# A change to a kernel

A Trainium2 kernel in raw Bass. Each change is traced through the code before it is run; then its result is given, and at the end why.

## The inputs

From the reference program:

~~~python
D_MODEL = 1024
BATCH = 1
SEQ = 2048
DEPTH = 2
DEC_BATCH = 1
DEC_SEQ = 64
PAST_LEN = 2048
CHUNK = 64
N_A_LAYERS = DEPTH // 2
N_B_LAYERS = DEPTH - N_A_LAYERS
D_RNN = D_MODEL
GATE_BLOCK = 256
N_GATE_BLOCKS = D_RNN // GATE_BLOCK
CONV_W = 4
LRU_C = 8.0
HEAD_DIM = 64
N_HEADS = D_MODEL // HEAD_DIM
N_KV = 2
GROUP = N_HEADS // N_KV
WINDOW = 128
WIN_CHUNKS = WINDOW // CHUNK
EPS = 1e-6
NEG = -1e30
kernel_name = "yoco_rglru_swa_sink_stream_step"
_drawn_inputs = setup_inputs
def setup_inputs(seed: int = 0) -> dict:
    key = jax.random.key(seed)
    ks = jax.random.split(key, 32)
    f32 = jnp.float32
    nrm = lambda k, shape, scale: jax.random.normal(k, shape, f32) * scale
    u = jax.random.uniform(ks[14], (N_A_LAYERS, D_RNN), f32, 0.9, 0.999)
    return {
        "x_prompt": nrm(ks[0], (BATCH, SEQ, D_MODEL), 1.0),
        "x_sample": nrm(ks[1], (DEC_BATCH, DEC_SEQ, D_MODEL), 1.0),
        "state_conv": nrm(ks[2], (N_A_LAYERS, DEC_BATCH, CONV_W - 1, D_RNN), 1.0),
        "state_rglru": nrm(ks[3], (N_A_LAYERS, DEC_BATCH, D_RNN), 0.5),
        "cache_k_win": nrm(ks[4], (DEC_BATCH, WINDOW, N_KV, HEAD_DIM), 1.0),
        "cache_v_win": nrm(ks[5], (DEC_BATCH, WINDOW, N_KV, HEAD_DIM), 1.0),
        "norm_a": 1.0 + nrm(ks[6], (N_A_LAYERS, D_MODEL), 0.02),
        "w_in_a": nrm(ks[7], (N_A_LAYERS, D_MODEL, 2 * D_RNN), D_MODEL ** -0.5),
        "conv_w": nrm(ks[8], (N_A_LAYERS, CONV_W, D_RNN), CONV_W ** -0.5),
        "conv_b": nrm(ks[9], (N_A_LAYERS, D_RNN), 0.02),
        "w_gate_x": nrm(ks[10], (N_A_LAYERS, N_GATE_BLOCKS, GATE_BLOCK, GATE_BLOCK), GATE_BLOCK ** -0.5),
        "b_gate_x": nrm(ks[11], (N_A_LAYERS, D_RNN), 0.02),
        "w_gate_a": nrm(ks[12], (N_A_LAYERS, N_GATE_BLOCKS, GATE_BLOCK, GATE_BLOCK), GATE_BLOCK ** -0.5),
        "b_gate_a": nrm(ks[13], (N_A_LAYERS, D_RNN), 0.02),
        "lru_lambda": jnp.log(u) - jnp.log1p(-u),
        "w_out_a": nrm(ks[15], (N_A_LAYERS, D_RNN, D_MODEL), D_RNN ** -0.5),
        "norm_kv": 1.0 + nrm(ks[16], (D_MODEL,), 0.02),
        "w_kv": nrm(ks[17], (D_MODEL, 2 * N_KV * HEAD_DIM), D_MODEL ** -0.5),
        "k_norm": 1.0 + nrm(ks[18], (HEAD_DIM,), 0.02),
        "norm_b": 1.0 + nrm(ks[19], (N_B_LAYERS, D_MODEL), 0.02),
        "w_in_b": nrm(ks[20], (N_B_LAYERS, D_MODEL, 2 * N_HEADS * HEAD_DIM), D_MODEL ** -0.5),
        "q_norm": 1.0 + nrm(ks[21], (N_B_LAYERS, HEAD_DIM), 0.02),
        "sinks": nrm(ks[22], (N_B_LAYERS, N_HEADS), 0.5),
        "w_out_b": nrm(ks[23], (N_B_LAYERS, N_HEADS * HEAD_DIM, D_MODEL), (N_HEADS * HEAD_DIM) ** -0.5),
    }
def setup_inputs(seed=0):
    import zlib
    import numpy as np
    out = dict(_drawn_inputs(seed))
    spreads = {}
    factors = {'b_gate_x': 7.186,
     'b_gate_a': 8.0,
     'norm_kv': 2.853,
     'k_norm': 2.835,
     'norm_b': 8.0,
     'q_norm': 8.0,
     'sinks': 8.0}
    for name, (base, spread) in spreads.items():
        noise = np.random.default_rng([zlib.crc32(name.encode()), seed]).standard_normal(out[name].shape)
        drawn = base * np.exp(spread * noise) if base else spread * noise
        out[name] = __import__('jax').numpy.asarray(drawn.astype(out[name].dtype))
    for name, factor in factors.items():
        out[name] = (out[name] * factor).astype(out[name].dtype)
    return out
~~~

## The kernel

This version passes the check below. Parts that the changes do not touch are left out, as marked.

~~~python
from contextlib import ExitStack
import concourse.bass as bass
from concourse import mybir
from concourse.alu_op_type import AluOpType as ALU
F32 = mybir.dt.float32
F32R = mybir.dt.float32r
ACT = mybir.ActivationFunctionType
AX = mybir.AxisListType
P = 128
D = 1024
NB = D // P
SAMPLE = 64
PROMPT = 2048
TOTAL = SAMPLE + PROMPT
WINDOW = 128
CHUNK = 64
HEAD = 64
# ... lines 18 to 20 left out
PT = 352
PN = TOTAL // PT
RT = 264
RN = TOTAL // RT
AT = 256
AN = PROMPT // AT
# ... lines 27 to 42 left out
def run_steps(eng, first, end, last, body):
# ... lines 44 to 48 left out
    for s in range(end, last):
# ... lines 50 to 54 left out
def build(nc, A):
    stack = ExitStack()
    with stack:
        def sem(name):
            return stack.enter_context(nc.semaphore(name))
# ... lines 60 to 71 left out
        ident = sb("ident", [P, P])
# ... lines 73 to 85 left out
        banks = [stack.enter_context(nc.psum_tensor(f"bank{i}", [P, 512], F32)) for i in range(4, 8)]
        s_banks = stack.enter_context(nc.psum_tensor("s_banks", [P, 4, 512], F32))
        bank = [s_banks[:, i, :] for i in range(4)] + [b[:, :] for b in banks]
# ... lines 89 to 111 left out
        def project_memory(tag, heads):
            with ExitStack() as own:
# ... lines 114 to 116 left out
                m.banks = [bank[(0 if heads else 4) + i] for i in range(4)]
                m.sum_bank = bank[4 if heads else 0]
# ... lines 119 to 143 left out
            m.evacuated = sem(f"{tag}_evacuated")
# ... lines 145 to 218 left out
        b1 = project_memory("b1", True)
        b1.first_weights, b1.next_units = False, 8
        b1.source, b1.dst, b1.unit, b1.gain = A["x1"], (A["qn"], A["sgb"]), U_B1, G_B
        mid.close()
        with ExitStack() as own:
            b = tensors(own)
            m = Parts()
            m.y_hi = [b(f"m_y_hi{i}", [P, NB, AT + SAMPLE], F32R) for i in range(2)]
            m.y_lo = [b(f"m_y_lo{i}", [P, NB, AT + SAMPLE], F32R) for i in range(2)]
            m.xres = b("m_xres", [P, 2, AT + SAMPLE])
            m.out = b("m_out", [P, 2, AT + SAMPLE])
            m.pt_a = b("m_pt_a", [P, 512])
            m.nmax = b("m_nmax", [P, 2, 4])
            m.nm = b("m_nm", [P, 2, 4])
            m.sm = b("m_sm", [P, 2, 4])
            m.es = b("m_es", [P, 2, 4])
            m.den = b("m_den", [P, 2, 4])
            m.dsum = b("m_dsum", [P, 2, 4])
            m.rden = b("m_rden", [P, 2, 4])
            used = (4 * NB + 4) * (AT + SAMPLE) + 512 + 7 * 8
            b("m_gap", [P, 2 * SLOTS_B * D - used])
# ... lines 240 to 249 stand in the diff
        m.xres_loaded, m.stored = sems("m_xres_loaded", 2), sems("m_stored", 2)
        m.k_scaled = sem("m_k_scaled")
        m.s_done = sem("m_s_done")
        m.max_done = sem("m_max_done")
        m.nm_done = sem("m_nm_done")
        m.sm_done = sem("m_sm_done")
        m.exp_done = sem("m_exp_done")
        m.es_done = sem("m_es_done")
        m.dsum_done = sem("m_dsum_done")
        m.rden_done = sem("m_rden_done")
        m.p_done = sem("m_p_done")
        m.t_done = sem("m_t_done")
        m.pta_done = sem("m_pta_done")
        m.ptb_done = sem("m_ptb_done")
        m.pv_done = sem("m_pv_done")
        m.y_done = sem("m_y_done")
        m.y_high = sem("m_y_high")
        m.y_low = sem("m_y_low")
        m.vt_done = sem("m_vt_done")
        m.va_done = sem("m_va_done")
        m.vb_done = sem("m_vb_done")
        m.out_done = sem("m_out_done")
        m.added = sem("m_added")
        m.p_zero = sem("m_p_zero")
        m.v_zero = sem("m_v_zero")
        three = ((0, 0), (0, 1), (1, 0))
        def nothing(s, j):
            pass
        def load_input(eng, m, s, blk):
            nx = m.x.shape[1]
            need(eng, m.x_lo, NB * s + blk + 1 - nx)
            need(eng, m.sq_done, NB * s + blk + 1 - nx)
            eng.dma_start(m.x[:, blk % nx, :], m.source.rearrange("(b p) t -> p b t", p=P)[:, blk, cols(s * PT, PT)])\
               .then_inc(m.x_loaded[blk % nx], 16)
        def high_input(eng, m, s, par, blk):
            nx, n = m.x.shape[1], NB * s + blk
            eng.wait_ge(m.x_loaded[blk % nx], 16 * ((NB // nx) * s + blk // nx + 1))
            if blk == 0:
                need(eng, m.proj_done, 2 * NB * (s - 1))
            nc.scalar.activation(m.hi[par][:, blk, :], m.x[:, blk % nx, :], ACT.Copy,
                                 scale=vec[:, m.gain, blk:blk + 1]).then_inc(m.x_hi, 1)
            need(eng, m.sq_added, n)
            nc.scalar.activation(m.sq[:, 0, :], m.x[:, blk % nx, :], ACT.Square).then_inc(m.sq_done, 1)
        def low_input(eng, m, s, par, blk):
            nx, n = m.x.shape[1], NB * s + blk
            eng.wait_ge(m.x_hi, n + 1)
            nc.vector.scalar_tensor_tensor(out=m.lo[par][:, blk, :], in0=m.x[:, blk % nx, :],
                                           scalar=vec[:, m.gain, blk:blk + 1], in1=m.hi[par][:, blk, :].bitcast(F32),
                                           op0=ALU.mult, op1=ALU.subtract).then_inc(m.x_lo, 1)
# ... lines 299 to 306 left out
        def run_project(eng, m, body):
# ... lines 308 to 310 left out
            with eng.Fori(0, (PN - 2) // 2) as i:
                body(i * 2 + 2, 0)
                body(i * 2 + 3, 1)
            body(PN, PN % 2)
        def project_sync(eng, m, starts):
            def body(s, par):
                for j in range(2 * NB):
                    if isinstance(s, int) and s == PN and j in starts:
                        starts[j]()
                    if known(s, 0, PN - 1) and j < NB:
                        load_input(eng, m, s, j)
                    if known(s, 1, PN):
# ... lines 323 to 333 left out
            for stored in m.stored:
                eng.wait_ge(stored, 16 * PN * NB // 2)
        def project_scalar(eng, m, after):
            def body(s, par):
                t = s - 1
                if known(s, 1, PN):
                    eng.wait_ge(m.ms_done, t + 1)
                    need(eng, m.evacuated, 2 * NB * t)
                    nc.scalar.activation(m.std[:, :], m.sum_bank[:, 0:PT], ACT.Sqrt, scale=1.0 / D,
                                         bias=eps[:, 0:1]).then_inc(m.std_done, 1)
                for j in range(2 * NB):
                    if known(s, 1, PN):
                        if m.heads and j < NB:
                            eng.wait_ge(m.evacuated, 2 * NB * t + j + 1)
# ... lines 348 to 355 left out
                    if known(s, 1, PN):
                        if m.heads and 2 <= j < NB + 2:
# ... lines 358 to 360 left out
                            nc.scalar.activation(m.qstd[:, :], bank[5 + q % 2][:, 0:PT], ACT.Sqrt,
                                                 scale=1.0 / HEAD, bias=eps[:, 0:1]).then_inc(m.qstd_done, 1)
                        if j >= NB:
                            eng.wait_ge(m.evacuated, 2 * NB * t + j + 1)
# ... lines 365 to 373 left out
        def decays(eng):
# ... lines 375 to 383 left out
            step(nc.vector.tensor_tensor(z, e, tmp, ALU.mult))
            step(nc.vector.tensor_tensor(z2, z, z, ALU.mult))
            step(nc.vector.memset(acc, 1.0 / (2 * LW_TERMS + 1)))
            for k in range(LW_TERMS - 1, -1, -1):
                step(nc.vector.tensor_tensor(acc, acc, z2, ALU.mult))
                step(nc.vector.tensor_scalar(acc, acc, 1.0 / (2 * k + 1), None, ALU.add))
            step(nc.vector.tensor_tensor(acc, acc, z, ALU.mult))
            step(nc.vector.tensor_scalar(tmp, vec[:, LAM, :], -1.0, 0.0, ALU.mult, ALU.max))
            step(nc.vector.scalar_tensor_tensor(out=tmp, in0=acc, scalar=2.0, in1=tmp, op0=ALU.mult, op1=ALU.add))
            nc.vector.tensor_scalar(neg_decay[:, :], tmp, -4.0, None, ALU.mult)
            nc.vector.tensor_scalar(decay[:, :], tmp, 4.0, None, ALU.mult).then_inc(lw_step, 1)
        def project_vector(eng, m, after):
            def norm_head(t, q):
# ... lines 397 to 400 left out
                nc.vector.tensor_tensor(m.out[:, place(q), :], m.q[:, q % 4, :], m.qstd[:, :], ALU.mult)\
# ... lines 402 to 412 left out
            def body(s, par):
                t = s - 1
                if known(s, 1, PN):
                    eng.wait_ge(m.std_done, t + 1)
                    nc.vector.reciprocal(m.std[:, :], m.std[:, :]).then_inc(m.rstd_done, 1)
                for j in range(2 * NB):
                    if known(s, 1, PN):
# ... lines 420 to 434 left out
                        nc.vector.tensor_tensor(dst, m.banks[j % 4][:, 0:PT], m.std[:, :], ALU.mult)\
                          .then_inc(m.evacuated, 1)
# ... lines 437 to 439 left out
            def branch(s, t, j):
# ... lines 441 to 444 left out
                for w0, o, width in parts:
                    op = nc.vector.tensor_tensor(m.xb[:, q, w0 + HALO:w0 + HALO + width], m.banks[j % 4][:, o:o + width],
                                                 m.std[:, o:o + width], ALU.mult)
                op.then_inc(m.evacuated, 1)
# ... lines 449 to 455 left out
                eng.wait_ge(m.evacuated, 2 * NB * t + j + 1)
                need(eng, m.stored[place(j)], stored_before(t, j))
                base = 6 * j if first else 3 * NB + 3 * n
                for tap in range(CONV):
                    if tap:
                        eng.wait_ge(m.conv_step, base + len(parts) * tap)
                    for w0, o, width in parts:
                        x = m.xb[:, q, w0 + tap:w0 + tap + width]
                        out = m.out[:, place(j), o:o + width]
                        if tap == 0:
                            op = nc.vector.tensor_scalar(out, x, vec[:, CW, j:j + 1], vec[:, CB, j:j + 1],
                                                         ALU.mult, ALU.add)
                        else:
                            op = nc.vector.scalar_tensor_tensor(out=out, in0=x, scalar=vec[:, CW + tap, j:j + 1],
                                                                in1=out, op0=ALU.mult, op1=ALU.add)
# ... lines 471 to 480 left out
        def project_tensor(eng, m, after):
            def head_sum(t, q):
                eng.wait_ge(m.q2_done, NB * t + q + 1)
                need(eng, m.qstd_done, NB * t + q - 1)
                nc.tensor.matmul(bank[5 + q % 2][:, 0:PT], head_ones[:, :], m.q2[:, q % 2, :], start=True, stop=True)\
                  .then_inc(m.qms_done, 1)
            def body(s, par):
                if not known(s, 1, PN):
                    return
                t, tp = s - 1, 1 - par
                for j in range(2 * NB):
                    eng.wait_ge(w_split, m.unit + j + 1)
                    need(eng, m.evacuated, 2 * NB * t + j - 3)
                    w = slot_of(m.unit + j)
                    for n, (kt, (pw, px)) in enumerate((kt, q) for kt in range(NB) for q in three):
# ... lines 496 to 498 left out
                        mm = nc.tensor.matmul(m.banks[j % 4][:, 0:PT], w[pw][:, kt * P:(kt + 1) * P], x[:, kt, :],
                                              start=(n == 0), stop=(n == 3 * NB - 1))
                    mm.then_inc(m.proj_done, 1)
# ... lines 502 to 517 left out
        def slot_of(u):
# ... lines 519 to 522 left out
            return slot(SLOTS_IN_B[u - U_B1], b1.extra) if u < U_OUT_B else slot(SLOTS_OUT_B[u - U_OUT_B])
        def high_part(eng, u, freed=None, count=0):
# ... lines 525 to 527 left out
            nc.scalar.activation(slot_of(u)[0], raw[:, u % 2, :], ACT.Copy).then_inc(w_high, 1)
# ... lines 529 to 542 left out
        def input_place(s, j):
            blk = j if isinstance(s, int) and s == 0 else j - 3
            return blk if known(s, 0, PN - 1) and 0 <= blk < NB else None
        def project_unit(m, s, j):
# ... lines 547 to 554 left out
            if s == PN and j:
                last_use = SLOTS_IN_B if m.heads else list(range(2 * NB))
                for k in range(m.next_units):
                    if j == last_use.index(SLOTS_OUT_B[k] if m.heads else k) + 1:
                        return m.unit + 2 * NB + k, m.proj_done, 2 * NB * (PN - 1) + j
            return None
        def recurrent_units(s, g):
# ... lines 562 to 566 left out
            if (s, g) in own:
                return [(U_GATE + own[s, g], a1.proj_done, 2 * NB * PN)]
# ... lines 569 to 584 left out
        EARLY = {(PN, 9): 0, (PN, 13): 1}
        def run_recurrent(eng, turn, last, after=None):
# ... lines 587 to 592 left out
            run_steps(eng, 2, RN - 2, last, body)
# ... lines 594 to 604 left out
        def recurrent_sync(eng):
# ... lines 606 to 624 left out
            def body(s, par):
                for g in range(NG):
# ... lines 627 to 652 left out
                    if isinstance(s, int) and (s, g) == (RN, 2):
# ... lines 654 to 656 left out
                        for blk in range(4):
                            load_input(eng, b1, 0, blk)
                    for blk in {(RN, 3): (4,), (RN + 1, 0): (5, 6), (RN + 1, 1): (7,)}.get((s, g), ()) \
                            if isinstance(s, int) else ():
                        load_input(eng, b1, 0, blk)
            def start():
                eng.wait_ge(a1.proj_done, 2 * NB * (PN - 1))
# ... lines 664 to 667 left out
            def start_gates():
                eng.wait_ge(a1.ms_done, PN)
                eng.wait_ge(a1.halo_set, NB * PN)
# ... lines 671 to 687 left out
        def recurrent_vector(eng):
# ... lines 689 to 693 left out
            def one_minus(s, par, g):
                n, q = NG * s + g, g % 2
                eng.wait_ge(r.a2_done, n + 1)
                nc.vector.scalar_tensor_tensor(out=r.th[:, q, :, :], in0=r.tr[:, q, :, :], scalar=1.0,
                                               in1=r.th[:, q, :, :], op0=ALU.add, op1=ALU.mult).then_inc(r.m2_done, 1)
            def gated_input(s, par, g):
                n, q = NG * s + g, g % 2
                eng.wait_ge(r.gates_read, 4 * n + 4)
                nc.vector.scalar_tensor_tensor(out=r.ti[:, q, :, :], in0=r.ti[:, q, :, :], scalar=1.0,
                                               in1=r.xc[:, g, :, :], op0=ALU.add, op1=ALU.mult).then_inc(r.ix_done, 1)
            def scan(s, par, g):
# ... lines 705 to 708 left out
                for blk in range(2):
                    c = 2 * g + blk
                    if first:
                        nc.vector.tensor_tensor_scan(r.th[:, q, blk, 0:SAMPLE], r.a[:, q, blk, 0:SAMPLE],
                                                     r.ti[:, q, blk, 0:SAMPLE], vec[:, H0, c:c + 1],
                                                     ALU.mult, ALU.add)
                        i = nc.vector.tensor_tensor_scan(r.th[:, q, blk, SAMPLE:RT], r.a[:, q, blk, SAMPLE:RT],
                                                         r.ti[:, q, blk, SAMPLE:RT], 0.0, ALU.mult, ALU.add)
                    else:
                        i = nc.vector.tensor_tensor_scan(r.th[:, q, blk, :], r.a[:, q, blk, :], r.ti[:, q, blk, :],
                                                         h_last[:, c:c + 1], ALU.mult, ALU.add)
# ... lines 720 to 729 left out
            def residual(pair, q):
# ... lines 731 to 734 left out
                nc.vector.tensor_tensor(r.x1[:, q, :], bank[4 + q][:, 0:RT], r.x1[:, q, :], ALU.add)\
# ... lines 736 to 738 left out
                nc.vector.tensor_scalar(r.x1_hi[:, q, :], r.x1[:, q, :], vec[:, G_KV, blk:blk + 1], None, ALU.mult)\
                  .then_inc(r.x1_high, 1)
                need(eng, r.sq_added, mth - 1)
                nc.vector.tensor_tensor(r.sq[:, q, :], r.x1[:, q, :], r.x1[:, q, :], ALU.mult).then_inc(r.sq_done, 1)
                eng.wait_ge(r.x1_high, mth + 1)
                nc.vector.scalar_tensor_tensor(out=r.x1_lo[:, q, :], in0=r.x1[:, q, :],
                                               scalar=vec[:, G_KV, blk:blk + 1], in1=r.x1_hi[:, q, :].bitcast(F32),
                                               op0=ALU.mult, op1=ALU.subtract).then_inc(r.x1_low, 1)
# ... lines 747 to 756 left out
            def tail_read(t):
# ... lines 758 to 763 left out
                nc.vector.tensor_tensor(r.k[:, :], bank[6][:, 0:RT], r.rstd[:, :], ALU.mult).then_inc(r.kv_read, 1)
                need(eng, r.v_stored, 16 * t)
                nc.vector.tensor_tensor(r.v[:, :], bank[7][:, 0:RT], r.rstd[:, :], ALU.mult).then_inc(r.kv_read, 1)
                eng.wait_ge(r.kv_read, 2 * t + 1)
                need(eng, r.kms_done, t)
                nc.vector.tensor_tensor(r.k2[:, :], r.k[:, :], r.k[:, :], ALU.mult).then_inc(r.k2_done, 1)
            def tail_norm(t):
# ... lines 771 to 773 left out
                nc.vector.scalar_tensor_tensor(out=r.k[:, :], in0=r.k[:, :], scalar=vec[:, KN, 0:1], in1=r.std[:, :],
                                               op0=ALU.mult, op1=ALU.mult).then_inc(r.k_done, 1)
# ... lines 776 to 799 left out
            def after_project(s, j):
                if isinstance(s, int) and (s, j) == (PN, NB):
                    decays(eng)
                if isinstance(s, int) and (s, j) in ((PN, 7), (PN, 12)):
                    turn(0, 0, 0 if j == 7 else 1)
            def after_slot(s, g):
                for blk in queries_inputs(s, g):
                    low_input(eng, b1, 0, 0, blk)
# ... lines 808 to 810 left out
        def recurrent_scalar(eng):
# ... lines 812 to 815 left out
            def gates(s, g):
                n, q = NG * s + g, g % 2
                need(eng, r.scan_done, 2 * (n - 1))
                for mat, dst in enumerate((r.ti, r.tr)):
                    for blk in range(2):
                        c = 2 * g + blk
                        eng.wait_ge(r.gates_done, 4 * n + 2 * mat + blk + 1)
                        nc.scalar.activation(dst[:, q, blk, :], bank[2 * mat + blk][:, 0:RT], ACT.Tanh, scale=0.5,
# ... lines 824 to 836 left out
            def turn(s, par, g):
# ... lines 838 to 842 left out
                if known(s, 2, RN + 1) and g == 2:
                    eng.wait_ge(r.ms_done, t + 1)
                    need(eng, r.k_done, t)
                    nc.scalar.activation(r.std[:, :], bank[5][:, 0:RT], ACT.Sqrt, scale=1.0 / D,
                                         bias=eps[:, 0:1]).then_inc(r.std_done, 1)
                if known(s, 2, RN + 1) and g == 3:
                    eng.wait_ge(r.rstd_done, t + 1)
                    eng.wait_ge(r.kms_done, t + 1)
                    nc.scalar.activation(r.std[:, :], bank[5][:, 0:RT], ACT.Sqrt, scale=1.0 / HEAD,
# ... lines 852 to 859 left out
            def after_slot(s, g):
                for blk in queries_inputs(s, g):
                    high_input(eng, b1, 0, 0, blk)
            project_scalar(eng, a1, after_project)
            run_recurrent(eng, turn, RN + 2, after_slot)
        def recurrent_gpsimd(eng):
# ... lines 866 to 871 left out
            def output(s, par, g):
# ... lines 873 to 875 left out
                nc.gpsimd.tensor_tensor(r.th[:, q, :, :], r.th[:, q, :, :], r.sg[:, q, :, :], ALU.mult)\
# ... lines 877 to 881 left out
            def scan_input(s, par, g):
# ... lines 883 to 885 left out
                nc.gpsimd.tensor_tensor(r.ti[:, q, :, :], r.ti[:, q, :, :], r.th[:, q, :, :], ALU.mult)\
# ... lines 887 to 906 left out
        def recurrent_tensor(eng):
            def gates(s, g):
# ... lines 909 to 912 left out
                for mat in range(2):
                    for ob in range(2):
                        need(eng, r.gates_read, 4 * (n - 1) + 2 * mat + ob + 1)
                        for i, (kt, (pw, px)) in enumerate((kt, c) for kt in range(2) for c in three):
                            at = (mat * 2 + kt) * 2 * P + ob * P
                            mm = nc.tensor.matmul(bank[2 * mat + ob][:, 0:RT], w[pw][:, at:at + P],
                                                  x[px][:, q, kt, :], start=(i == 0), stop=(i == 5))
                        mm.then_inc(r.gates_done, 1)
            def kv(t, blk):
# ... lines 922 to 926 left out
                for o in range(2):
                    w = slot(UNITS_GATE + o)
                    for i, (pw, px) in enumerate(three):
                        mm = nc.tensor.matmul(bank[6 + o][:, 0:RT], w[pw][:, blk * P:(blk + 1) * P],
                                              (r.x1_hi, r.x1_lo)[px][:, blk % 2, :],
                                              start=(blk == 0 and i == 0), stop=(blk == NB - 1 and i == 2))
                mm.then_inc(r.kv_mm, 1)
            def out(t, tp, blk):
# ... lines 935 to 944 left out
                for i, (kt, (pw, px)) in enumerate((kt, c) for kt in range(NB) for c in three):
                    mm = nc.tensor.matmul(bank[4 + blk % 2][:, 0:RT], w[pw][:, kt * P:(kt + 1) * P],
                                          (r.y_hi, r.y_lo)[px][tp][:, kt, :], start=(i == 0), stop=(i == 3 * NB - 1))
                mm.then_inc(r.out_done, 1)
            def token_sum(t):
                eng.wait_ge(r.sq_added, NB * (t + 1))
                eng.wait_ge(r.resid_done, NB * (t + 1))
                nc.tensor.matmul(bank[5][:, 0:RT], ones[:, :], r.acc[:, :], start=True, stop=True)\
                  .then_inc(r.ms_done, 1)
            def key_sum(t, last):
                eng.wait_ge(r.k2_done, t + 1)
                if not last:
                    eng.wait_ge(r.resid_done, NB * (t + 1) + 2)
                nc.tensor.matmul(bank[5][:, 0:RT], head_ones[:, :], r.k2[:, :], start=True, stop=True)\
                  .then_inc(r.kms_done, 1)
            def turn(s, par, g):
                pair, tail = back_pair(s, g), known(s, 2, RN + 1)
                if isinstance(s, int) and (s, g) == (0, 0):
                    eng.wait_ge(a1.std_done, PN)
                if isinstance(s, int) and (s, g) == (1, 2):
                    eng.wait_ge(a1.evacuated, 2 * NB * PN)
# ... lines 966 to 989 left out
            project_tensor(eng, b1, after_queries)
        q_src = A["qn"].rearrange("(b p) t -> p b t", p=P)
        sgb_src = A["sgb"].rearrange("(b p) t -> p b t", p=P)
        k_src = A["k"].rearrange("(n d) t -> d n t", d=HEAD)
        k0_src = A["k0"].rearrange("(n d) t -> d n t", d=HEAD)
# ... lines 995 to 1006 left out
        def out_bank(ts, blk):
            return bank[6] if isinstance(ts, int) and ts == AN and blk % 2 else bank[7]
# ... lines 1009 to 1012 left out
        def attention_sync(eng):
            def tile(s, par, parts=range(4)):
                done = m.tile_loaded[par]
                if isinstance(s, int) and s == 0:
                    eng.dma_start(m.q[0][:, 0, :, :], q_src[:, :, 0:SAMPLE]).then_inc(done, 16)
                    for e in range(2):
                        half = m.k[0][e * HEAD:(e + 1) * HEAD, :, :]
                        eng.dma_start(half[:, :, 0:WINDOW], k0_src).then_inc(done, 16)
                        eng.dma_start(half[:, :, WINDOW:WINDOW + SAMPLE], k_src[:, :, 0:SAMPLE]).then_inc(done, 16)
                    eng.dma_start(m.vt[0][:, 0:WINDOW], A["v0"]).then_inc(done, 16)
                    eng.dma_start(m.vt[0][:, WINDOW:WINDOW + SAMPLE], A["v"][:, 0:SAMPLE]).then_inc(done, 16)
                    return
                at = (s - 1) * AT + SAMPLE
# ... lines 1026 to 1028 left out
                w0, width = (WINDOW, AT) if first else (0, WINDOW + AT)
                for part in parts:
                    if part == 0:
                        for e in range(2):
                            eng.dma_start(m.k[par][e * HEAD:(e + 1) * HEAD, :, w0:w0 + width],
                                          k_src[:, :, cols(at - WINDOW + w0, width)]).then_inc(done, 16)
                    if part == 1:
                        eng.dma_start(m.vt[par][:, w0:w0 + width], A["v"][:, cols(at - WINDOW + w0, width)])\
                           .then_inc(done, 16)
                    for j in ((), (0,), (1, 2), (3,))[part]:
                        eng.dma_start(m.q[par][:, j, :, :], q_src[:, :, cols(at + j * CHUNK, CHUNK)])\
                           .then_inc(done, 16)
            def tile_gate(s, par):
                if isinstance(s, int) and s == 0:
                    eng.dma_start(m.sg[0][:, :, 0:SAMPLE], sgb_src[:, :, 0:SAMPLE]).then_inc(m.sg_loaded[0], 16)
                else:
                    eng.dma_start(m.sg[par][:, :, :], sgb_src[:, :, cols((s - 1) * AT + SAMPLE, AT)])\
                       .then_inc(m.sg_loaded[par], 16)
            def start():
                eng.wait_ge(b1.proj_done, 2 * NB * (PN - 1))
                eng.wait_ge(b1.x_lo, NB * PN)
                eng.wait_ge(b1.sq_done, NB * PN)
                for stored in b1.stored:
# ... lines 1052 to 1063 left out
            def load_residual(ts, blk):
                nth = NB * (ts - 1) + blk
                need(eng, m.added, nth - 1)
                eng.dma_start(m.xres[:, blk % 2, 0:AT], x1_dst[:, blk, cols((ts - 1) * AT + SAMPLE, AT)])\
                   .then_inc(m.xres_loaded[blk % 2], 16)
            project_sync(eng, b1, {0: start})
            eng.wait_ge(b1.proj_done, 2 * NB * PN)
# ... lines 1071 to 1075 left out
            for blk in range(NB):
                need(eng, m.added, NB * (AN - 1) + blk - 1)
                eng.dma_start(m.xres[:, blk % 2, 0:AT], x1_dst[:, blk, TOTAL - AT:TOTAL])\
                   .then_inc(m.xres_loaded[blk % 2], 16)
                eng.dma_start(m.xres[:, blk % 2, AT:AT + SAMPLE], x1_dst[:, blk, 0:SAMPLE])\
# ... lines 1081 to 1093 left out
        def valid(s, i):
            return WINDOW - CHUNK * (i // 2) if isinstance(s, int) and s == 1 and i < 4 else 0
        def attention_tensor(eng):
            def scores(s, par, i):
                u, (j, n) = unit_of(s, i), divmod(i, 2)
                if i == 0:
                    eng.wait_ge(m.k_scaled, s + 1)
                need(eng, m.exp_done, 4 * (u - 1))
                v0 = valid(s, i)
                for e in range(2):
                    rows = slice(e * HEAD, (e + 1) * HEAD)
                    for bp in range(2):
                        blk = 4 * n + 2 * bp
                        mm = nc.tensor.matmul(s_banks[:, 2 * (i % 2) + e, bp * 192 + v0:(bp + 1) * 192],
                                              m.q[par][rows, j, blk:blk + 2, :].rearrange("p b t -> p (b t)"),
                                              m.k[par][rows, n, j * CHUNK + v0:j * CHUNK + 192],
                                              start=True, stop=True, skip_group_check=True)
                mm.then_inc(m.s_done, 1)
            def transpose_p(s, par, i):
                u = unit_of(s, i)
                eng.wait_ge(m.p_done, u + 1)
                need(eng, m.pta_done, u)
                need(eng, m.ptb_done, u)
                if i == 0:
                    eng.wait_ge(m.va_done, s + 1)
# ... lines 1119 to 1126 stand in the diff
                need(eng, m.pta_done, before)
                need(eng, m.ptb_done, before)
                loaded(eng, s, par)
                if isinstance(s, int) and s == 1:
                    eng.wait_ge(m.v_zero, 1)
                pairs = 2 if isinstance(s, int) and s == 0 else 5
# ... lines 1133 to 1139 stand in the diff
                eng.wait_ge(m.pta_done, u + 1)
                eng.wait_ge(m.ptb_done, u + 1)
                eng.wait_ge(m.va_done, s + 1)
# ... lines 1143 to 1154 stand in the diff
                last = isinstance(ts, int) and ts == AN
                eng.wait_ge(w_split, U_OUT_B + blk + 1)
                eng.wait_ge(m.y_low, 2 + 8 * ts)
                need(eng, m.added, nth - 1 if last and blk else nth)
                w = slot_of(U_OUT_B + blk)
                for n, (kt, (pw, px)) in enumerate((kt, c) for kt in range(NB) for c in three):
                    mm = nc.tensor.matmul(out_bank(ts, blk)[:, 0:width], w[pw][:, kt * P:(kt + 1) * P],
                                          (m.y_hi, m.y_lo)[px][tp][:, kt, 0:width], start=(n == 0),
                                          stop=(n == 3 * NB - 1))
                mm.then_inc(m.out_done, 1)
            def body(s, par):
                for i in range(units(s)):
                    one, two, ob = lagged_unit(s, par, i, 1), lagged_unit(s, par, i, 2), out_block(s, i)
                    scores(s, par, i)
                    if two:
                        values(*two)
                    if one:
                        transpose_p(*one)
                    if ob:
                        output(ob[0], par if i < 2 else 1 - par, ob[1], AT)
                    if i == 0:
                        transpose_v(s, par)
            eng.wait_ge(b1.evacuated, 2 * NB * PN)
            run_attention(eng, body)
            s, par = LAST, LAST % 2
            for i in range(2):
# ... lines 1181 to 1183 left out
                output(s - 2, par, NB - 2 + i, AT)
            for blk in range(NB):
                output(s - 1, 1 - par, blk, AT + SAMPLE)
        def attention_vector(eng):
            def scale_keys(s, par):
                loaded(eng, s, par)
                w0, w1 = (0, WINDOW + SAMPLE) if isinstance(s, int) and s == 0 else (0, WINDOW + AT)
                if isinstance(s, int) and s == 1:
                    w0 = WINDOW
                nc.vector.tensor_scalar(m.k[par][:, :, w0:w1], m.k[par][:, :, w0:w1], kq_scale[:, 0:1], None,
                                        ALU.mult).then_inc(m.k_scaled, 1)
            def maximum(s, par, i):
                u, q, n = unit_of(s, i), i % 2, i % 2
                v0 = valid(s, i)
                if v0 and i < 2:
                    eng.wait_ge(m.t_done, u - 1)
                    nc.vector.memset(m.p[:, q, :, 0:WINDOW], 0.0).then_inc(m.p_zero, 1)
                eng.wait_ge(m.s_done, u + 1)
                pair = s_banks[:, 2 * q:2 * q + 2, 0:384].rearrange("p e (b k) -> p e b k", b=2)
                nc.vector.tensor_reduce(m.nmax[:, q, :].rearrange("p (e b) -> p e b", e=2), pair[:, :, :, v0:192],
                                        AX.X, ALU.max, negate=True).then_inc(m.max_done, 1)
                eng.wait_ge(m.max_done, u + 1)
                need(eng, m.exp_done, 4 * (u - 1))
                nc.vector.tensor_tensor(m.nm[:, q, :], m.nmax[:, q, :], neg_sink[:, 4 * n:4 * n + 4], ALU.min)\
                  .then_inc(m.nm_done, 1)
                eng.wait_ge(m.nm_done, u + 1)
                need(eng, m.es_done, u - 1)
                nc.vector.tensor_tensor(m.sm[:, q, :], m.nm[:, q, :], sink[:, 4 * n:4 * n + 4], ALU.add)\
                  .then_inc(m.sm_done, 1)
            def normalise(s, par, i):
                u, q = unit_of(s, i), i % 2
                eng.wait_ge(m.exp_done, 4 * u + 4)
                eng.wait_ge(m.es_done, u + 1)
                nc.vector.tensor_tensor(m.dsum[:, q, :], m.den[:, q, :], m.es[:, q, :], ALU.add).then_inc(m.dsum_done, 1)
                eng.wait_ge(m.dsum_done, u + 1)
                nc.vector.reciprocal(m.rden[:, q, :], m.dsum[:, q, :]).then_inc(m.rden_done, 1)
                eng.wait_ge(m.rden_done, u + 1)
                for k in range(4):
                    op = nc.vector.tensor_scalar(m.p[:, q, k, :], m.p[:, q, k, :], m.rden[:, q, k:k + 1], None, ALU.mult)
                op.then_inc(m.p_done, 1)
            def read_pt_b(s, i):
# ... lines 1225 to 1235 stand in the diff
                need(eng, m.y_low, u - 1)
                eng.wait_ge(m.sg_loaded[par], s * 8 + (16 if par == 0 else 8))
                c0 = j * CHUNK
                nc.vector.tensor_tensor(m.y[:, q, :, :], bank[6][:, 0:AT].rearrange("p (b t) -> p b t", b=4),
                                        m.sg[par][:, 4 * n:4 * n + 4, c0:c0 + CHUNK], ALU.mult).then_inc(m.y_done, 1)
                eng.wait_ge(m.y_done, u + 1)
                dst = y_part(m.y_hi, s, par, i)
                nc.vector.tensor_copy(dst, m.y[:, q, :, :]).then_inc(m.y_high, 1)
            def add(ts, blk, width):
                nth, q = NB * (ts - 1) + blk, blk % 2
                eng.wait_ge(m.out_done, nth + 1)
                eng.wait_ge(m.xres_loaded[q], residual_count(ts, blk))
                each = 2 if isinstance(ts, int) and ts == AN else 1
                need(eng, m.stored[q], 16 * (4 * (ts - 1) + each * (blk // 2)))
                nc.vector.tensor_tensor(m.out[:, q, 0:width], out_bank(ts, blk)[:, 0:width], m.xres[:, q, 0:width], ALU.add)\
                  .then_inc(m.added, 1)
            def body(s, par):
                for i in range(units(s)):
                    one, two, ob = lagged_unit(s, par, i, 1), lagged_unit(s, par, i, 2), out_block(s, i)
# ... lines 1255 to 1260 left out
                    if ob:
                        add(ob[0], ob[1], AT)
# ... lines 1263 to 1266 left out
            def after_project(s, j):
                if isinstance(s, int) and (s, j) == (PN, 12):
                    loaded(eng, 1, 1)
                    nc.vector.memset(m.vt[1][:, 0:WINDOW], 0.0).then_inc(m.v_zero, 1)
                    scale_keys(0, 0)
            project_vector(eng, b1, after_project)
# ... lines 1273 to 1277 left out
            add(s - 2, NB - 2, AT)
            gate(*one)
            add(s - 2, NB - 1, AT)
            for blk in range(NB):
                add(s - 1, blk, AT + SAMPLE)
        def y_part(parts, s, par, i):
            j, n = divmod(i, 2)
            if isinstance(s, int) and s == 0:
                return parts[AN % 2][:, 4 * n:4 * n + 4, AT:AT + SAMPLE]
            return parts[par][:, 4 * n:4 * n + 4, j * CHUNK:(j + 1) * CHUNK]
# ... lines 1288 to 1291 left out
        def attention_scalar(eng):
            def store(ts, blk, width):
                nth = NB * (ts - 1) + blk
                eng.wait_ge(m.added, nth + 1)
                eng.dma_start(y_dst[:, blk, cols((ts - 1) * AT + SAMPLE, AT)], m.out[:, blk % 2, 0:AT])\
                   .then_inc(m.stored[blk % 2], 16)
                if width > AT:
                    eng.dma_start(y_dst[:, blk, 0:SAMPLE], m.out[:, blk % 2, AT:width]).then_inc(m.stored[blk % 2], 16)
            def exps(s, i):
                u, q = unit_of(s, i), i % 2
                v0 = valid(s, i)
                eng.wait_ge(m.nm_done, u + 1)
                need(eng, m.t_done, u - 1)
                if v0 and i < 2:
                    eng.wait_ge(m.p_zero, i + 1)
                for e in range(2):
                    for bp in range(2):
                        k = 2 * e + bp
                        nc.scalar.activation(m.p[:, q, k, v0:192],
                                             s_banks[:, 2 * q + e, bp * 192 + v0:(bp + 1) * 192], ACT.Exp,
                                             bias=m.nm[:, q, k:k + 1], accum_out=m.den[:, q, k:k + 1])\
                          .then_inc(m.exp_done, 1)
                eng.wait_ge(m.sm_done, u + 1)
                nc.scalar.activation(m.es[:, q, :], m.sm[:, q, :], ACT.Exp).then_inc(m.es_done, 1)
            def read_pt_a(s, i):
                u = unit_of(s, i)
                eng.wait_ge(m.t_done, u + 1)
                need(eng, m.pv_done, u)
                nc.scalar.activation(m.pt_a[:, :], bank[4][:, :], ACT.Copy).then_inc(m.pta_done, 1)
            def read_v(s, par):
                n = 1 if isinstance(s, int) and s == 0 else 4
                eng.wait_ge(m.vt_done, s + 1)
                nc.scalar.activation(m.v[par][:, 0:n, :], bank[4][:, 0:n * P].rearrange("p (a b) -> p a b", a=n),
                                     ACT.Copy).then_inc(m.va_done, 1)
            def body(s, par):
                for i in range(units(s)):
                    one = lagged_unit(s, par, i, 1)
                    exps(s, i)
                    if one:
                        read_pt_a(one[0], one[2])
                    ob = out_block(s, i)
                    if ob:
                        store(ob[0], ob[1], AT)
                    if i == 0:
                        read_v(s, par)
            run_attention(eng, body)
            s, par = LAST, LAST % 2
            one = lagged_unit(s, par, 0, 1)
            read_pt_a(one[0], one[2])
            store(s - 2, NB - 2, AT)
            store(s - 2, NB - 1, AT)
            for blk in range(NB):
                store(s - 1, blk, AT + SAMPLE)
        def attention_gpsimd(eng):
            def low(s, par, i):
                u, q = unit_of(s, i), i % 2
                eng.wait_ge(m.y_high, u + 1)
                nc.gpsimd.tensor_tensor(y_part(m.y_lo, s, par, i), m.y[:, q, :, :],
                                        y_part(m.y_hi, s, par, i).bitcast(F32), ALU.subtract).then_inc(m.y_low, 1)
            run_attention(eng, lambda s, par: [low(s, par, i) for i in range(units(s))])
        block = stack.enter_context(nc.Block())
        @block.sync
        def _(eng):
            nc.disable_value_cache = True
            eng.dma_start(vec[:, :, :], A["vec"]).then_inc(const_loaded, 16)
            eng.dma_start(sink[:, :], A["sinks"]).then_inc(const_loaded, 16)
            eng.dma_start(halo[:, :, :], conv0).then_inc(const_loaded, 16)
            recurrent_sync(eng)
            eng.dma_start(A["k_prompt"], A["k"][:, TOTAL - WINDOW:TOTAL]).then_inc(misc_stored, 16)
            eng.dma_start(A["v_prompt"], A["v"][:, TOTAL - WINDOW:TOTAL]).then_inc(misc_stored, 16)
            eng.dma_start(A["k_sample"][:, 0:WINDOW - SAMPLE], A["k0"][:, SAMPLE:WINDOW]).then_inc(misc_stored, 16)
            eng.dma_start(A["k_sample"][:, WINDOW - SAMPLE:WINDOW], A["k"][:, 0:SAMPLE]).then_inc(misc_stored, 16)
            eng.dma_start(A["v_sample"][:, 0:WINDOW - SAMPLE], A["v0"][:, SAMPLE:WINDOW]).then_inc(misc_stored, 16)
            eng.dma_start(A["v_sample"][:, WINDOW - SAMPLE:WINDOW], A["v"][:, 0:SAMPLE]).then_inc(misc_stored, 16)
            attention_sync(eng)
            nc.disable_value_cache = False
        @block.gpsimd
        def _(eng):
            load_unit(eng, 0)
            load_unit(eng, 1)
            nc.gpsimd.memset(ident[:, :], 0.0).then_inc(const_pool, 1)
            eng.wait_ge(const_pool, 1)
            nc.gpsimd.affine_select(out=ident[:, :], in_=ident[:, :], compare_op=ALU.not_equal, fill=1.0, base=0,
# ... lines 1375 to 1379 left out
        def _(eng):
# ... lines 1381 to 1386 left out
            project_scalar(eng, b1, nothing)
            attention_scalar(eng)
        @block.vector
        def _(eng):
# ... lines 1391 to 1394 left out
            for e in range(2):
                nc.vector.memset(head_ones[e * HEAD:(e + 1) * HEAD, e * HEAD:(e + 1) * HEAD], 1.0)\
                  .then_inc(const_made, 1)
            eng.wait_ge(const_loaded, 16 * N_CONST)
            nc.vector.tensor_scalar(neg_sink[:, :], sink[:, :], -1.0, None, ALU.mult).then_inc(const_made, 1)
            nc.vector.tensor_scalar(kq_scale[:, :], vec[:, QN, 0:1], HEAD ** -0.5, None, ALU.mult)\
              .then_inc(const_made, 1)
            nc.vector.tensor_scalar(half_bias[:, :, :], vec[:, B_X:B_A + 1, :], 0.5, None, ALU.mult)\
# ... lines 1403 to 1411 left out
INPUTS = {"xT": (D, TOTAL), "conv0": (D, HALO), "k0": (P, WINDOW), "v0": (P, WINDOW),
          "weights": (UNITS, P, D), "vec": (P, 16, NB), "sinks": (P, 8)}
OUTPUTS = {"yT": (D, TOTAL), "conv_prompt": (D, HALO), "conv_sample": (D, HALO), "h_prompt": (P, NB),
           "h_sample": (P, NB), "k_prompt": (P, WINDOW), "v_prompt": (P, WINDOW), "k_sample": (P, WINDOW),
           "v_sample": (P, WINDOW)}
SCRATCH = {"xc": (D, TOTAL), "sga": (D, TOTAL), "x1": (D, TOTAL), "qn": (D, TOTAL), "sgb": (D, TOTAL),
           "k": (P, TOTAL), "v": (P, TOTAL)}
def layout(inputs):
# ... lines 1420 to 1437 left out
    return {
        "xT": np.ascontiguousarray(np.concatenate([g["x_sample"][0], g["x_prompt"][0]], 0).T),
        "conv0": np.ascontiguousarray(g["state_conv"][0, 0].T),
        "k0": np.ascontiguousarray(g["cache_k_win"][0].reshape(WINDOW, P).T),
        "v0": np.ascontiguousarray(g["cache_v_win"][0].reshape(WINDOW, P).T),
        "weights": np.ascontiguousarray(weights),
        "vec": np.ascontiguousarray(vec),
        "sinks": np.ascontiguousarray(np.repeat(sinks, HEAD, 0)),
# ... lines 1446 to 1452 left out
def kernel(**inputs):
# ... lines 1454 to 1462 left out
    def rows(a):
# ... lines 1464 to 1466 left out
    def window(a):
        return np.ascontiguousarray(a.T).reshape(1, WINDOW, 2, HEAD)
    return (y[None, SAMPLE:], y[None, :SAMPLE], rows(o["conv_prompt"]), state(o["h_prompt"]),
            window(o["k_prompt"]), window(o["v_prompt"]), rows(o["conv_sample"]), state(o["h_sample"]),
            window(o["k_sample"]), window(o["v_sample"]))
~~~

## The check

Each version is built for the chip and then run in the instruction-level simulator with its race detector on. The run must end, and the outputs must be finite and agree with the reference within bounds. A version can fail by a data race, a semaphore race, a deadlock, NaN or inf, wrong values, a read of memory that it has not written, or a refusal by the build. The simulator fills memory that was never written with NaN and refuses most reads of bytes that still belong to an earlier tile. The race detector takes semaphore waits and drains, with what follows from them, as order. Queue order serves between TensorE's matmuls and transposes, except in the row-tile case below; on another engine it does not order a compute instruction's write after an earlier compute instruction's read, whatever the distance. It also counts as data races, when nothing orders them, two engines on one PSUM bank and 32-partition quadrant, reads included; two matmuls from different row tiles of one tiling mode into one bank and quadrant; and two Pool instructions in which different Q7 cores both read or both write the same 16 partitions, the cores being counted from each operand's start partition. A wait on an engine's compute instruction covers its earlier compute instructions. Most reads of SBUF or PSUM bytes last written under another tensor's name are refused, padding included.

## Change 1, to the kernel above

~~~diff
--- before.py
+++ after.py
@@ -240,10 +240,10 @@
             m.q = [b(f"m_q{i}", [P, AT // CHUNK, NB, CHUNK]) for i in range(2)]
             m.k = [b(f"m_k{i}", [P, 2, WINDOW + AT]) for i in range(2)]
             m.vt = [b(f"m_vt{i}", [P, WINDOW + AT]) for i in range(2)]
-            m.v = [b(f"m_v{i}", [P, 5, P]) for i in range(2)]
+            m.v = [b(f"m_v{i}", [P, 6, P]) for i in range(2)]
             m.p = b("m_p", [P, 2, 4, 192])
             m.sg = [b(f"m_sg{i}", [P, NB, AT]) for i in range(2)]
-            m.pt_b = b("m_pt_b", [P, 512])
+            m.pt_b = b("m_pt_b", [P, 256])
             m.y = b("m_y", [P, 2, 4, CHUNK])
         m.sg_loaded = sems("m_sg_loaded", 2)
         m.tile_loaded = sems("m_tile_loaded", 2)
@@ -1119,8 +1119,9 @@
                     eng.wait_ge(m.vb_done, s + 1)
                 for k in range(4):
                     nc.tensor.transpose(bank[4][:, k * P:(k + 1) * P], m.p[:, i % 2, k, 0:P], ident[:, :])
-                for k in range(4):
-                    mm = nc.tensor.transpose(bank[5][:, k * P:(k + 1) * P], m.p[:, i % 2, k, CHUNK:192], ident[:, :])
+                for e in range(2):
+                    last = m.p[:, i % 2, 2 * e:2 * e + 2, WINDOW:WINDOW + CHUNK]
+                    mm = nc.tensor.transpose(bank[5][:, e * P:(e + 1) * P], last, ident[:, :])
                 mm.then_inc(m.t_done, 1)
             def transpose_v(s, par):
                 before = unit_of(s, 0)
@@ -1133,7 +1134,8 @@
                 for k in range(min(pairs, 4)):
                     nc.tensor.transpose(bank[4][:, k * P:(k + 1) * P], m.vt[par][:, k * CHUNK:k * CHUNK + P], ident[:, :])
                 k = pairs - 1
-                nc.tensor.transpose(bank[5][:, 0:P], m.vt[par][:, k * CHUNK:k * CHUNK + P], ident[:, :])\
+                nc.tensor.transpose(bank[5][:, 0:P], m.vt[par][:, k * CHUNK:k * CHUNK + P], ident[:, :])
+                nc.tensor.transpose(bank[5][0:HEAD, P:2 * P], m.vt[par][:, pairs * CHUNK:(pairs + 1) * CHUNK], ident[:, :])\
                   .then_inc(m.vt_done, 1)
             def values(s, par, i):
                 u, (j, n) = unit_of(s, i), divmod(i, 2)
@@ -1143,12 +1145,15 @@
                 eng.wait_ge(m.vb_done, s + 1)
                 need(eng, m.y_done, u)
                 for e in range(2):
-                    out = bank[6][e * HEAD:(e + 1) * HEAD, 0:AT]
-                    nc.tensor.matmul(out, m.v[par][:, j, n * HEAD:(n + 1) * HEAD], m.pt_a[:, e * AT:(e + 1) * AT],
-                                     start=True, stop=False, skip_group_check=True)
-                    mm = nc.tensor.matmul(out, m.v[par][HEAD:P, j + 1, n * HEAD:(n + 1) * HEAD],
-                                          m.pt_b[HEAD:P, e * AT:(e + 1) * AT], start=False, stop=True,
-                                          skip_group_check=True)
+                    nc.tensor.matmul(bank[6][e * HEAD:(e + 1) * HEAD, 0:AT], m.v[par][:, j, n * HEAD:(n + 1) * HEAD],
+                                     m.pt_a[:, e * AT:(e + 1) * AT], start=True, stop=False, skip_group_check=True)
+                for bp in range(2):
+                    rows = slice(bp * HEAD, (bp + 1) * HEAD)
+                    for e in range(2):
+                        mm = nc.tensor.matmul(bank[6][e * HEAD:(e + 1) * HEAD, bp * P:(bp + 1) * P],
+                                              m.v[par][rows, j + 2 - bp, n * HEAD:(n + 1) * HEAD],
+                                              m.pt_b[rows, e * P:(e + 1) * P], start=False, stop=True,
+                                              skip_group_check=True)
                 mm.then_inc(m.pv_done, 1)
             def output(ts, tp, blk, width):
                 nth = NB * (ts - 1) + blk
@@ -1225,11 +1230,12 @@
                 u = unit_of(s, i)
                 eng.wait_ge(m.t_done, u + 1)
                 need(eng, m.pv_done, u)
-                nc.vector.tensor_copy(m.pt_b[HEAD:P, :], bank[5][HEAD:P, :]).then_inc(m.ptb_done, 1)
+                nc.vector.tensor_copy(m.pt_b[:, :], bank[5][:, 0:2 * P]).then_inc(m.ptb_done, 1)
             def read_v(s, par):
                 pairs = 2 if isinstance(s, int) and s == 0 else 5
                 eng.wait_ge(m.vt_done, s + 1)
-                nc.vector.tensor_copy(m.v[par][:, pairs - 1, :], bank[5][:, 0:P]).then_inc(m.vb_done, 1)
+                nc.vector.tensor_copy(m.v[par][:, pairs - 1, :], bank[5][:, 0:P])
+                nc.vector.tensor_copy(m.v[par][0:HEAD, pairs, :], bank[5][0:HEAD, P:2 * P]).then_inc(m.vb_done, 1)
             def gate(s, par, i):
                 u, (j, n), q = unit_of(s, i), divmod(i, 2), i % 2
                 eng.wait_ge(m.pv_done, u + 1)
~~~

### Trace

**Step 1. The hunks.**
- Hunk 1: `m.v[0..1]` grows from 5 to 6 slots of 128 words. `m.pt_b` shrinks from 512 to 256 words.
- Hunk 2 (`transpose_p`): bank 5 now receives two transposes of a `[P, 2, 64]` slice of `m.p`, at columns `e*128`. Before, it received four transposes of 128 keys. `t_done` is kept.
- Hunk 3 (`transpose_v`): an added transpose writes `bank[5][0:64, 128:256]` from `m.vt` columns `pairs*64..`. `vt_done` moves onto it.
- Hunk 4 (`values`): two full-K matmuls go into bank 6, then four K=64 matmuls at partitions 0 and 64. `pv_done` is on the last.
- Hunk 5 (`read_pt_b`, `read_v`): the copy out of bank 5 covers all 128 partitions and 256 columns. An added copy fills `m.v[par][0:HEAD, pairs, :]`, and `vb_done` moves onto it.

**Step 2. Space.** Two `m.v` tensors gain 128 words each, which is 256 words per partition. `m.pt_b` loses 256 words. The net change is zero. `used` counts the tensors up to `m.rden`, and `m.v` and `m.pt_b` are allocated after `m_gap`, so the gap sum does not change.

**Step 3. Does the new `transpose_p` give the right layout?** `m.p[:, q, k, :]` has 128 query partitions, with `k = 2*e + bp` and 192 keys. The slice `2*e:2*e+2, 128:192` has 2 × 64 = 128 free elements in the order (bp, key). Its transpose puts probability (bp, key) on partition `bp*64 + key` and the query on column `e*128 + query`. Bank 5 columns 0 to 255 are therefore all written, on all 128 partitions.

Legality: the partitions come from dim 0, and the later dims step 192 and 1 words inside a row, which the Trainium skill's SBUF page allows. Whether the builder's `transpose` accepts a three-dimensional input is not shown by any printed line. The element count matches the `[128, 128]` output, so no refusal can be derived from this.

**Step 4. Is `pt_b` covered, and is its copy ordered?** `m.pt_b[:, :]` is `[128, 256]`, and the source `bank[5][:, 0:2 * P]` is `[128, 256]`. The copy follows `eng.wait_ge(m.t_done, u + 1)`, and `t_done` sits on the last transpose, which covers the earlier ones. Overwriting `pt_b` follows `need(eng, m.pv_done, u)`, which is unit u-1's last matmul. All bytes are written under the name `m_pt_b` before `values` passes `eng.wait_ge(m.ptb_done, u + 1)`. This closes.

**Step 5. Are the `m.v` slots right at first, middle and last trips?** Slot k holds keys `k*64 .. k*64+127`.
- s = 0: `pairs = 2`. Scalar fills slot 0 and Vector fills slot 1. The new transpose takes `vt` columns 128:192, loaded by `m.vt[0][:, WINDOW:WINDOW + SAMPLE]`, and fills slot 2 rows 0:64.
- s ≥ 1: `pairs = 5`. The new columns are 320:384, inside `WINDOW + AT = 384`. Slot 5 is the last of 6, and its rows 0:64 are filled.

For query chunk j, the last 64 keys start at `(j+2)*64`. With bp = 0, rows 0:64 of slot `j + 2` begin at key `(j+2)*64`. With bp = 1, rows 64:128 of slot `j + 1` begin at `(j+1)*64 + 64`, which is the same key. At j = 3, bp = 0 reads slot 5 rows 0:64, which are written. At s = 0, j = 0 it reads slot 2 rows 0:64, also written. The unwritten upper half of slot 5 is never read.

**Step 6. Are the two `read_v` copies safe?** Both follow `eng.wait_ge(m.vt_done, s + 1)`. The increment of `vb_done` on the second covers the first, since a wait on an engine's compute instruction covers its earlier compute instructions. Slot reuse at s follows `vt_done` of s. That transpose is issued after `values` of s-2 on the same TensorE stream, and the Trainium skill's TensorE page says matmuls start and complete in program order. `transpose_p` at i = 0 waits on `vb_done` before it overwrites bank 5. Nothing is left unordered here.

**Step 7. Do the accumulation bits work in `values`?** The e = 0 matmul has `start=True` and writes partitions 0–63, columns 0–255 of bank 6. It clears and sets bits in quadrants 0 and 1. The e = 1 matmul does the same for quadrants 2 and 3. The four `start=False` matmuls then land on columns whose bits are set, so each adds. The columns `bp*128 + query` agree with `pt_a`'s `e*256 + bp*128 + query`. In issue order the sum is right.

**Step 8. Do the four small matmuls share a bank across row tiles?** The row tile follows the start partition of the stationary and moving operands. The trip is, in order:
- bp 0, e 0: operand rows 0:64, K = 64, row tile 0; output bank 6 partitions 0–63, columns 0–127.
- bp 0, e 1: row tile 0; output partitions 64–127, columns 0–127.
- bp 1, e 0: operand rows 64:128, row tile 64; output bank 6 partitions 0–63, columns 128–255.
- bp 1, e 1: row tile 64; output partitions 64–127, columns 128–255.

All four use one tiling mode, 64 × 64. The first and third write bank 6, quadrants 0 and 1, from row tiles 0 and 64. The second and fourth do the same in quadrants 2 and 3. Between them the code issues only matmuls: there is no `wait_ge`, and the only increment is `mm.then_inc(m.pv_done, 1)` at the end.

Does TensorE's queue order close it? The check says that order does not serve across row tiles, and counts two matmuls from different row tiles of one mode into one bank and quadrant. Do disjoint columns help? The Trainium skill's PSUM page says bank and quadrant decide, not address, and that such writes raise a collision or give silently wrong sums. Nothing closes this.

**Step 9. Is this newly introduced?** The removed lines used only `m.v[par][HEAD:P, ...]` with `m.pt_b[HEAD:P, ...]`. That is one 64-row tile per output, after a full 128-row matmul, so no two row tiles of one mode met. `scores` does use both row halves, but sends them to different banks by `2 * (i % 2) + e`. The new loop has no such separation, and it runs for every unit from s = 0.

**Step 10. The rest.** The added V transpose has K = 128 and output partitions 0–63, so it shares row tile 0 with its neighbours. `gate` reads bank 6 after `pv_done`, and the next `values` follows `need(eng, m.y_done, u)`. No further fault appears.

**Step 11. Weighing.** Layout, space, slots and accumulation arithmetic all hold. The one unclosed finding is the pair of 64-row tiles writing bank 6, same quadrants, with nothing between them. It is met at the first `values` call. A builder refusal of the three-dimensional transpose input is a smaller possibility that no printed line supports. The forecast is a data race, a PSUM bank conflict between row tiles.

Verdict before the run: it fails with a data race (chance of passing: 6 in 100).

### Result

The version was refused by the build.

~~~text
AssertionError: matmul: the stationary operand (lhsT) lowers to [[1536, 128], [192, 2], [1, 64]], which must be a [K, M] pattern with exactly one free dimension (got 3 dims including the partition dim); slice or rearrange lhsT so its free dims merge (the compiler back end: "RHS AP can only have one free dimension")
  line 1183, in attention_tensor: run_attention(eng, body)
  line 1087, in run_attention: body(s, s % 2)
  line 1177, in body: transpose_p(*one)
  line 1124, in transpose_p: mm = nc.tensor.transpose(bank[5][:, e * P:(e + 1) * P], last, ident[:, :])
~~~

## Trying a fix

The message refuses line 1124: `last` is the stationary operand, with 128 partitions of pitch 1536, then `[192, 2], [1, 64]`. Each `k` row of `m.p` holds 192 keys, so two 64-key tails leave a gap and cannot merge into one free dimension. Change 1 set this off; the printed V transposes take flat slices. A repair must keep bank 5's layout, (bp, key) on partitions and query on columns: one 64-column transpose per `k = 2 * e + bp`, written at partition `bp * HEAD`, leaves `pt_b` and its readers alone. The build stopped before the race of step 8: row tiles 0 and 64 both write bank 6 in the same quadrants. It needs order, so the last bp 0 matmul increments a semaphore which TensorE awaits before bp 1.

~~~diff
--- before.py
+++ after.py
@@ -263,4 +263,5 @@
         m.ptb_done = sem("m_ptb_done")
         m.pv_done = sem("m_pv_done")
+        m.half_done = sem("m_half_done")
         m.y_done = sem("m_y_done")
         m.y_high = sem("m_y_high")
@@ -1121,6 +1122,7 @@
                     nc.tensor.transpose(bank[4][:, k * P:(k + 1) * P], m.p[:, i % 2, k, 0:P], ident[:, :])
                 for e in range(2):
-                    last = m.p[:, i % 2, 2 * e:2 * e + 2, WINDOW:WINDOW + CHUNK]
-                    mm = nc.tensor.transpose(bank[5][:, e * P:(e + 1) * P], last, ident[:, :])
+                    for bp in range(2):
+                        mm = nc.tensor.transpose(bank[5][bp * HEAD:(bp + 1) * HEAD, e * P:(e + 1) * P],
+                                                 m.p[:, i % 2, 2 * e + bp, WINDOW:WINDOW + CHUNK], ident[:, :])
                 mm.then_inc(m.t_done, 1)
             def transpose_v(s, par):
@@ -1150,4 +1152,7 @@
                 for bp in range(2):
                     rows = slice(bp * HEAD, (bp + 1) * HEAD)
+                    if bp:
+                        mm.then_inc(m.half_done, 1)
+                        eng.wait_ge(m.half_done, u + 1)
                     for e in range(2):
                         mm = nc.tensor.matmul(bank[6][e * HEAD:(e + 1) * HEAD, bp * P:(bp + 1) * P],
~~~

Each new stationary operand has one free dimension of 64. The four transposes fill bank 5 columns 0 to 255 on all partitions, and the last keeps `t_done`. All use K = 128, so they bring no row-tile clash. `half_done` rises once per `values` call, so `u + 1` is exact; `y_done` orders the next unit. Space is unchanged. The remaining risks are the transpose output at partition 64, one semaphore more, and an unseen fault behind the refusal; they weigh little. Chance of passing: 85 in 100.

The patched version was refused by the build.

~~~text
DOES NOT COMPILE: (Matmult: I-19292)Source Kernel "kernel:"File "kernel.py",line 1125 [INTERNAL_ERROR] [NCC_IBIR151] PSUM partition on transpose matrix multiplication outputs must be 0, got partition 64 instead!
[cut]
~~~

### A second try, on top of the first

The run shows that the first refusal is gone and that the first patch fell short. The compiler now refuses line 1125, the patched transpose, as error NCC_IBIR151: a transposing matmul must write from PSUM partition 0, and with `bp` = 1 the output starts at `bp * HEAD` = 64. The rest of the message is cut. An ordinary matmul with `m.p` stationary and `ident` moving computes `in.T @ identity`, the same values, and may start there: `values` already writes `bank[6][e * HEAD:(e + 1) * HEAD, ...]` with `e` = 1. Each call is a finished group, since bank 5 sums nothing; `start=True` clears bits, not the neighbour's data. The other printed transposes, the added V transpose at `bank[5][0:HEAD, ...]` among them, start at partition 0 and stay.

~~~diff
--- before.py
+++ after.py
@@ -1123,6 +1123,7 @@
                 for e in range(2):
                     for bp in range(2):
-                        mm = nc.tensor.transpose(bank[5][bp * HEAD:(bp + 1) * HEAD, e * P:(e + 1) * P],
-                                                 m.p[:, i % 2, 2 * e + bp, WINDOW:WINDOW + CHUNK], ident[:, :])
+                        mm = nc.tensor.matmul(bank[5][bp * HEAD:(bp + 1) * HEAD, e * P:(e + 1) * P],
+                                              m.p[:, i % 2, 2 * e + bp, WINDOW:WINDOW + CHUNK], ident[:, :],
+                                              start=True, stop=True, skip_group_check=True)
                 mm.then_inc(m.t_done, 1)
             def transpose_v(s, par):
~~~

The output form is one that `values` already uses: M = 64 at partition 0 or 64, with K = 128, so no second row tile appears. The identity product keeps each probability within fp32 accuracy, and `t_done` still follows all four. New risks are a NaN or rounding through the products and a fault not yet reached, as the build has not ended once; the semaphore between the row tiles is also untested. Passing is likely. Chance of passing: 86 in 100.

The patched version passed the check.

The run confirms that identity matmuls into partitions 0 and 64 build and give right values, and that the patched version is race-free (not run on a chip). The patch cures the refusal. It gives up the two 128-column transposes for four 64-column matmuls, and any overlap between the `bp` 0 and `bp` 1 matmuls. No run had the other hunks without the `half_done` hunk, so no run shows that it is needed. That `u + 1` counts the calls of `values` rests on `unit_of`, whose lines are left out; the printed waits on `pv_done` count the same way. The printed code shows no other place to mend.

## Why change 1 failed

The rule that decides is the message's own: a stationary operand may have one free dimension, and `nc.tensor.transpose` passes its input as that operand. Two free dims of more than one element each merge only where the outer step equals the inner step times the inner count; here it is 192 against 64. Before the change the transposes took `m.p[:, i % 2, k, CHUNK:192]`, one `k` at a time, which is a single run.

On a chip. The build refuses this version, so no program exists and nothing reaches a chip.

The trace in hindsight. Step 3 went wrong. It had the pattern in hand, "the later dims step 192 and 1 words inside a row", and then set the question aside: "The element count matches the `[128, 128]` output, so no refusal can be derived from this." Equal element counts were taken to be enough. The printed code hinted otherwise: `scores` flattens its stationary `m.q` slice with `.rearrange("p b t -> p (b t)")`, and the other stationary operands printed have one free dim.

Step 11 repeated the dismissal.

Steps 8 and 9 named a second fault, the 64-row tiles that write bank 6. The build stopped before it, and the patched version already has the `half_done` wait, so no run shows it; the check's stated rule supports it.

To carry over. When a change feeds a slice over two free dims to a TensorE transpose or as a stationary operand, check that the outer step equals the inner step times the inner count, so that the dims merge into one. A matching element count does not settle it.
